# A change to a kernel

A Trainium2 kernel in raw Bass. Each change is traced through the code before it is run; then its result is given, and at the end why.

## The inputs

From the reference program:

~~~python
D_MODEL = 1024
BATCH = 1
SEQ = 256
DEPTH = 2
N_META = 16
BLOCK = 128
PAD = BLOCK - N_META
ROPE_THETA = 10000.0
NORM_EPS = 1e-6
MASK_VALUE = -1e30
MLA_HEADS = 8
MLA_Q_LORA = 256
MLA_KV_LORA = 128
MLA_NOPE = 64
MLA_ROPE = 32
MLA_V = 64
MLA_QK = MLA_NOPE + MLA_ROPE
SB_HEADS = 8
SB_HEAD_DIM = 64
DIFF_HEADS = 4
DIFF_HEAD_DIM = 64
DIFF_V_DIM = 2 * DIFF_HEAD_DIM
N_BRANCHES = 3
MLA_OUT = MLA_HEADS * MLA_V
SB_OUT = SB_HEADS * SB_HEAD_DIM
DIFF_QK = DIFF_HEADS * 2 * DIFF_HEAD_DIM
DIFF_OUT = DIFF_HEADS * DIFF_V_DIM
BRANCH_WIDTH = MLA_OUT + SB_OUT + DIFF_OUT
D_FF = 4 * D_MODEL
IN_SIZES = (MLA_Q_LORA, MLA_KV_LORA, MLA_ROPE,
            SB_OUT, SB_OUT, SB_OUT,
            DIFF_QK, DIFF_QK, DIFF_OUT,
            N_BRANCHES * D_MODEL)
IN_COLS = sum(IN_SIZES)
MOBA_HEAD_DIM = 128
MOBA_HEADS = D_MODEL // (2 * MOBA_HEAD_DIM)
MOBA_BLOCK = 256
MOBA_TOPK = 3
MOBA_QBLOCK = 32
GLA_DV = 128
GLA_HEADS = D_MODEL // (2 * GLA_DV)
GLA_DK = GLA_DV // 2
def setup_inputs(seed=0):
    out = dict(first_inputs(seed))
    for name, value in second_inputs(seed + 1).items():
        if name != "x":
            out[name + "_2"] = value
    return out
def setup_inputs(seed=0):
    import zlib
    import numpy as np
    out = dict(_drawn_inputs(seed))
    spreads = {}
    factors = {'mla_cq_norm_g': 8.0,
     'mla_ckv_norm_g': 6.136,
     'mla_q_norm_g': 8.0,
     'mla_k_norm_g': 7.693,
     'diff_q_norm_g': 3.447,
     'diff_k_norm_g': 3.57,
     'diff_out_norm_g': 3.11,
     'gate_b': 6.011,
     'rpe_bias_2': 10.772,
     'ev_gk_b_2': 8.0,
     'ev_norm_2': 27.923,
     'od_a_log_2': 3.989,
     'od_norm_2': 34.313}
    for name, (base, spread) in spreads.items():
        noise = np.random.default_rng([zlib.crc32(name.encode()), seed]).standard_normal(out[name].shape)
        drawn = base * np.exp(spread * noise) if base else spread * noise
        out[name] = __import__('jax').numpy.asarray(drawn.astype(out[name].dtype))
    for name, factor in factors.items():
        out[name] = (out[name] * factor).astype(out[name].dtype)
    return out
~~~

## The kernel

This version passes the check below. Parts that the changes do not touch are left out, as marked.

~~~python
import math
from contextlib import contextmanager
import numpy as np
import concourse.bass as bass
from concourse import mybir
F32 = mybir.dt.float32
ALU = mybir.AluOpType
ACT = mybir.ActivationFunctionType
AX = mybir.AxisListType.X
P = 128
D = 1024
DC = D // P
# ... lines 13 to 15 left out
DEPTH = 2
# ... lines 17 to 32 left out
CAP = 64
NOV = SEQ * TOPK // (CAP + 1) + 1
# ... lines 35 to 49 left out
def shape_constants():
# ... lines 51 to 88 left out
    c["before"] = i[:, None] < i[None]
# ... lines 90 to 94 left out
    at, out = 0, {}
# ... lines 96 to 99 left out
CONST_W = [("ident", P), ("ones", P), ("causal_add", SW), ("strict_neg", SW), ("strict_add", SW), ("scan_keep", SW),
           ("mla_cos", 48), ("mla_sin", 48), ("df_cos", 96), ("df_sin", 96), ("mb_add", 384), ("cum", P),
           ("chunk_ones", P), ("strictT", P), ("levelT", 6 * P), ("gla_causalT", CH), ("gla_keep", SEQ),
           ("bucket_rev", 512), ("before", P), ("iota", SEQ), ("token", 2), ("entry", NOV)]
# ... lines 104 to 111 left out
def dense_parts():
    def wide(name, index, c0, n, rows=D, step=256, r0=0):
        return [(name, index, r0, rows, c0 + s * step, step) for s in range(n)]
    parts = []
    for L in range(DEPTH):
# ... lines 117 to 128 left out
    shared = [wide(f"sh_w_{n}_2", L, 0, 1) if n != "down" else wide("sh_w_down_2", L, 0, 1, 256, D)
              for L in range(DEPTH) for n in ("gate", "up", "down")]
# ... lines 131 to 143 left out
        self.sem, self.n, self.known = nc.alloc_semaphore(name), 0, known.get(name, {})
        self.at, self.turns, self.loop = {}, {}, None
    def up(self, instruction, *what):
        instruction.then_inc(self.sem, 1)
        self.n += 1
        if what:
            self.at[what] = self.n
        return self.n
    def mark(self, *what):
        self.at[what] = self.n
# ... lines 154 to 158 left out
        what, i = self.loop
# ... lines 160 to 178 left out
def build(nc, io, out_ap, known):
    te, ve, ac, po, sp = nc.tensor, nc.vector, nc.scalar, nc.gpsimd, nc.sync
    sb = nc.alloc_sbuf_tensor
    PS = nc.alloc_psum_tensor("PS", [P, 8, 512], F32)
# ... lines 183 to 195 left out
    AR = sb("AR", [P, ARENA_N], F32)
# ... lines 197 to 233 left out
    def ps(*what):
        return PS[:, bank_of.get(what, 0), :]
    ident, ones = cst("ident"), cst("ones")
    ONE = EPSC[:, 2:3]
    S = SEQ
# ... lines 239 to 306 left out
    M_M8, M_RP, M_Y = ar.get(2, 8), ar.get(2, 72), ar.get(2, D)
# ... lines 308 to 311 left out
    M_HT, M_EX, M_XG, M_XT = ar.get(2, D), ar.get(2, 2, S), ar.get(DC, P), ar.get(D)
    M_PM, M_PWT, M_IW = ar.get(2, 2, CAP), ar.get(2, P), ar.get(NENT // 2 + 2, 3)
    M_IX = sb("IX", [P, 2], mybir.dt.uint32)
    M_NUM = ar.get(SEQ)
    tokens = [nc.dram_tensor(f"tokens{L}", (SEQ, D), F32, kind="Internal").ap() for L in range(DEPTH)]
    tokens_stored = [nc.alloc_semaphore(f"tokens_stored{L}") for L in range(DEPTH)]
    numbered = [nc.alloc_semaphore(f"numbered{L}") for L in range(DEPTH)]
    first_numbered = [nc.alloc_semaphore(f"first_numbered{L}") for L in range(DEPTH)]
    tokens_landed = [nc.alloc_semaphore(f"tokens_landed{L}") for L in range(DEPTH)]
    M_HB, M_YE, M_HM = ar.get(2, P), ar.get(2, 512), ar.get(256)
    M_MEM, M_ENT = ar.get(NOV, NE), ar.get(NOV)
    M_T1, M_FP, M_RP1, M_EID = ar.get(NOV, NE), ar.get(NE), ar.get(2, NE), ar.get(4 + NOV)
    B_GU, B_X, B_D = 4, 5, (6, 7)
# ... lines 325 to 329 left out
    def repeat(engine, done, n, *what):
        before = done.n
# ... lines 332 to 335 left out
        done.turns[what] = done.n - before
        if isinstance(n, int):
            done.n = before + n * done.turns[what]
    def tensor_program():
        PE, VE, AC = PES[0], VES[0], ACS[0]
# ... lines 341 to 344 left out
        def mm(out, lhsT, rhs, start=True, stop=True):
            return te.matmul(out, lhsT, rhs, start=start, stop=stop, skip_group_check=True)
# ... lines 347 to 349 left out
        def bank(what, *readers):
# ... lines 351 to 359 left out
            return PS[:, b, :]
# ... lines 361 to 374 left out
        def feature_steps(what, src, kc, width, n_slots, readers, fresh=None):
# ... lines 376 to 388 left out
        def token_steps(what, src, kc, tiles, n_slots, readers, step=256):
# ... lines 390 to 430 left out
        def first_layer(L):
# ... lines 432 to 568 left out
            with repeat(te, PE, 4, "ff1", L) as i:
                for s in range(4):
                    te.wait_ge(dense.ready[(n0 + s) % 4], 16 * ((n0 + s) // 4 + 1) + 16 * i)
                    slot = dense.slot(n0 + s, DC, 256)
                    for j in range(2):
                        b = 2 * s + j
                        te.wait_ge(VE.sem, VE.of("ff1 squared", L, b) - per + per * i)
                        if b == 2:
                            te.wait_ge(VE.sem, VE.of("ff1 ada", L) - per + per * i)
                            ada_sum(PS[:, b, T:T + 6], ("ff1 ada sums", L))
                        PE.up(sum_k(PS[:, b, lo:T], [slot[:, k, j * P:(j + 1) * P] for k in range(DC)],
# ... lines 580 to 588 left out
            with repeat(te, PE, 4, "ff2", L) as i:
                te.wait_ge(VE.sem, VE.of("ff2 added", L) - per + per * i)
                for s in range(4):
                    te.wait_ge(dense.ready[(n0 + s) % 4], 16 * ((n0 + s) // 4 + 1) + 16 * i)
                    slot = dense.slot(n0 + s, DC, 256)
                    for j in range(2):
                        for k in range(DC):
                            m = mm(PS[:, j, lo:T], slot[:, k, j * P:(j + 1) * P], F[:, 8 * s + k, lo:T],
                                   start=s == 0 and k == 0, stop=s == 3 and k == 7)
                    PE.up(m, "ff2 used", L, s)
                    if s == 0:
                        ada_sum(PS[:, 2, 0:6], ("ff2 ada sums", L))
# ... lines 601 to 799 left out
                        o = bank(("vn", t, r, q), VE)[r0:r0 + 64, :]
                        for h in range(4):
                            j = 4 * q + h
                            mm(o[:, h * P:(h + 1) * P], TT[:, j, r0:r0 + 64], VB[:, j, :], start=True, stop=False)
                            m = mm(o[:, h * P:(h + 1) * P], KCT[:, j, r0:r0 + 64], O_STATE[:, j, :], start=False, stop=True)
                        PE.up(m, "vn", t, r, q)
                    te.wait_ge(VE.sem, VE.of("vn", t, r, 1))
                    o = bank(("odd o", t, r), AC)
                    for j in range(8):
                        mm(o[:, j * CH:(j + 1) * CH], O_STATE[:, j, :], O_QC[:, j, t * P + r0:t * P + r0 + CH], start=True, stop=False)
                        m = mm(o[:, j * CH:(j + 1) * CH], VN[:, j, :], DT[:, j, r0:r0 + CH], start=False, stop=True)
                    PE.up(m, "odd o", t, r)
                    os = [bank(("kv", t, r, q), VE) for q in range(2)]
                    for j in range(8):
                        m = mm(os[j // 4][:, (j % 4) * P:(j % 4 + 1) * P], KEND[r0:r0 + 64, j, :], VN[r0:r0 + 64, j, :])
                    PE.up(m, "kv", t, r)
            run(norm_heads(("odd",), 2, [O_MIX[:, 0:4, :], O_MIX[:, 4:8, :]]))
            te.wait_ge(VE.sem, VE.of("odd mix"))
            layer_norm("odd ln", ("odd out",), feature_steps(("odd out",), O_MIX, DC, S, 4, lambda j: VE))
        def moe_layer(L):
            ring = experts[L]
            o = [bank(("router", L, t), AC) for t in range(2)]
            for k in range(DC):
                te.wait_ge(VE.sem, VE.of("moe h", L, k))
                for t in range(2):
                    m = mm(o[t][:, 0:NE], H[:, k, t * P:(t + 1) * P], RTR[:, L, k, :], start=k == 0, stop=k == DC - 1)
            PE.up(m, "router", L)
            held.extend((4, 5))
            for t in range(2):
                for q in range(2):
                    what = ("ht", L, t, q)
                    o = bank(what, AC)
                    for c in range(4):
                        m = transposed(o[:, c * P:(c + 1) * P], H[:, 4 * q + c, t * P:(t + 1) * P])
                    PE.up(m, *what)
            for bk in (4, 5):
                for done, label in owed[bk]:
                    te.wait_ge(done.sem, done.of(*label))
                owed[bk] = []
                slot = take(DC, 256)
                for f in range(2):
                    m = sum_k(PS[:, bk, f * S:(f + 1) * S], [slot[:, k, f * P:(f + 1) * P] for k in range(DC)],
                              [H[:, k, 0:S] for k in range(DC)])
                PE.up(m, "shared gate up", L, bk)
                used()
            te.wait_ge(VE.sem, VE.of("sel", L))
            o = bank(("ranks", L), VE)
            mm(o[:, 0:NE], cst("before"), M_SEL[:, 0, :])
            mm(o[:, NE:2 * NE], cst("before"), M_SEL[:, 1, :], stop=False)
            mm(o[:, NE:2 * NE], ones, M_SEL[:, 0, :], start=False)
            mm(o[:, 2 * NE:3 * NE], ones, M_SEL[:, 0, :], stop=False)
            PE.up(mm(o[:, 2 * NE:3 * NE], ones, M_SEL[:, 1, :], start=False), "ranks", L)
            held.clear()
            for b in range(8):
                for done, label in owed[b]:
                    te.wait_ge(done.sem, done.of(*label))
                owed[b] = []
            def numbers(p, *label):
                for t in range(2):
                    m = mm(PS[:, B_D[1], 0:3], M_PM[:, t], M_WA[:, t, bass.ds(p, 1), :], start=t == 0, stop=t == 1)
                PE.up(m, *label)
            te.wait_ge(VE.sem, VE.of("chosen 0", L))
            numbers(0, "numbers 0", L)
            te.wait_ge(VE.sem, VE.of("shared hidden", L))
            slot = take(2, D)
            for q in range(2):
                for t in range(2):
                    m = sum_k(PS[:, 2 * t + q, :], [M_EX[:, 1, k, t * P:(t + 1) * P] for k in range(2)],
                              [slot[:, k, 512 * q:512 * q + 512] for k in range(2)])
            PE.up(m, "shared down", L)
            used()
            def gather(half, what):
                for c in range(4):
                    m = transposed(PS[:, B_X, c * P:(c + 1) * P], M_XT[:, (4 * half + c) * P:(4 * half + c + 1) * P])
                PE.up(m, *what)
            def gate_up(slots, what):
                for g in range(2):
                    w = [slots(2 * g + e, DC, 256) for e in range(2)]
                    for k in range(DC):
                        for e in range(2):
# ... lines 880 to 893 stand in the diff
                PE.up(m, *what, q)
            def turn_hidden(what):
                for f in range(2):
                    m = transposed(PS[:, B_D[0], f * P:(f + 1) * P], M_HM[:, f * P:(f + 1) * P])
                PE.up(m, *what)
            def landed(first):
                def of(j, k, w):
                    te.wait_ge(*ring.landed(first + j))
                    return ring.slot(first + j, k, w)
                return of
            def landed_in(first, i):
                def of(j, k, w):
                    sem, count = ring.landed(first + j)
                    te.wait_ge(sem, count + 16 * i)
# ... lines 908 to 935 stand in the diff
            gather(0, ("first x0", L))
            te.wait_ge(AC.sem, AC.of("first x0", L))
            gather(1, ("first x1", L))
            static = lambda done, label: done.of(*label)
            pair(("pair", L, 0), 0, landed(0), 32, False, static)
            for p in range(1, STATIC):
                pair(("pair", L, p), p, landed(6 * p - 2), 16 * (p + 2), True, static)
            n0 = 6 * STATIC - 2
            with repeat(te, PE, NE // 2 - 1 - STATIC, "pairs", L) as i:
                pair(("pairs", L), i + STATIC, landed_in(n0, i), 16 * (STATIC + 2) + 16 * i, True,
                     lambda done, label: done.of(*label) + done.turns_of("pairs", L) * i)
            PE.mark("before more", L)
            turns = te.value_load(NTI[0:1, L:L + 1], min_val=1, max_val=1 + NOV // 2)
            with repeat(te, PE, turns, "more", L) as i:
                pair(("more", L), i + (NE // 2 - 1), landed_in(n0 + 6 * (NE // 2 - 1 - STATIC), i), 16 * (NE // 2 + 1) + 16 * i, True,
                     lambda done, label: done.of(*label) + done.turns_of("more", L) * i)
            te.wait_ge(VE.sem, VE.of("before more", L) + VE.turns_of("more", L) * turns)
            te.wait_ge(AC.sem, AC.of("before more", L) + AC.turns_of("more", L) * turns)
            return turns
        def moe_end(L, turns):
            ring = tails[L]
            def slots(j, k, w):
                te.wait_ge(ring[j], 16)
                return WM[:, 4 + j, 0:k * w].rearrange("p (k w) -> p k w", k=k)
            te.wait_ge(VE.sem, VE.of("last weights", L))
            w = [slots(e, 2, D) for e in range(2)]
            for q in range(2):
                for f in range(2):
                    for e in range(2):
                        m = mm(PS[e * CAP:(e + 1) * CAP, B_D[q], :], M_HB[:, f, e * CAP:(e + 1) * CAP],
                               w[e][:, f, 512 * q:512 * q + 512], start=f == 0, stop=f == 1)
                PE.up(m, "last down", L, q)
            te.wait_ge(tokens_landed[L], 16 * (NE // 2 + 1) + 16 * turns)
            for q in range(2):
                te.wait_ge(VE.sem, VE.of("last ye", L, q))
                for t in range(2):
                    m = mm(PS[:, 2 * t + q, :], M_PWT[:, t, :], M_YE[:, q, :], start=False, stop=False)
                PE.up(m, "summed", L, q)
            for b in range(8):
                owed[b] = []
            te.wait_ge(VE.sem, VE.of("y", L, 0))
            te.wait_ge(AC.sem, AC.of("y", L, 1))
            te.wait_ge(VE.sem, VE.of("y", L, 2))
            te.wait_ge(AC.sem, AC.of("y", L, 3))
            def y_turned():
                for c in range(DC):
                    o = bank(("yt", L, c), VE)
                    for t in range(2):
                        m = transposed(o[:, t * P:(t + 1) * P], M_Y[:, t, c * P:(c + 1) * P])
                    PE.up(m, "yt", L, c)
                    yield
            layer_norm(("ffn ln", L), ("yt", L), y_turned())
        te.wait_ge(first_loads, 64)
        te.wait_ge(VE.sem, VE.of("acc zeroed"))
        for L in range(DEPTH):
            first_layer(L)
        te.wait_ge(VE.sem, VE.of("ff2 ends", DEPTH - 1))
        ada_sum(PS[:, 0, 0:6], ("last ada sums",))
        te.wait_ge(VE.sem, VE.of("modulations"))
        te.wait_ge(later_loads, 64)
        even_mixer()
        turns = moe_layer(0)
        PE, VE, AC = PES[1], VES[1], ACS[1]
        moe_end(0, turns)
        odd_mixer()
        turns = moe_layer(1)
        PE, VE, AC = PES[2], VES[2], ACS[2]
        moe_end(1, turns)
    def vector_program():
        PE, VE, AC = PES[0], VES[0], ACS[0]
        def own():
            ve.wait_ge(VE.sem, VE.so_far())
        def copy(what, dst, src):
            ve.wait_ge(PE.sem, PE.of(*what))
            VE.up(ve.tensor_copy(dst, src), *what)
        def rms_apply(what, dst, src, n, width, gain):
            ve.wait_ge(AC.sem, AC.of(*what, "scale"))
            for j in range(n):
                VE.up(ve.scalar_tensor_tensor(dst[:, j, :], src[:, j, :], gain(j), ST[:, 0:width], ALU.mult, ALU.mult))
        def even_steps(what, n, dst):
# ... lines 1016 to 1025 left out
        def norm_rope(what, TMt, gain, d, nope, cos, sin, work, L):
# ... lines 1027 to 1037 left out
            x1, x2 = TMt[:, :, :, nope:nope + hf], TMt[:, :, :, nope + hf:d]
# ... lines 1039 to 1045 left out
            VE.up(ve.tensor_tensor(t4[0], x1, cb, ALU.mult))
            VE.up(ve.tensor_tensor(t4[1], x2, sbn, ALU.mult))
            VE.up(ve.tensor_tensor(t4[2], x1, sbn, ALU.mult))
            own()
            VE.up(ve.tensor_tensor(x1, t4[0], t4[1], ALU.subtract))
# ... lines 1051 to 1080 left out
        def first_layer(L):
# ... lines 1082 to 1228 left out
            with repeat(ve, VE, 4, "ff1", L) as i:
                for b in range(8):
# ... lines 1231 to 1233 left out
                    if b == 2:
                        ve.wait_ge(PE.sem, PE.of("ff1 ada sums", L) + PE.turns_of("ff1", L) * i)
                        VE.up(ada_out(PS[:, b, T:T + 6], bass.ds(i * 6 + 48 * L, 6)))
# ... lines 1237 to 1241 left out
            with repeat(ve, VE, 4, "ff2", L) as i:
                ve.wait_ge(PE.sem, PE.of("ff2 ada sums", L) + PE.turns_of("ff2", L) * i)
                VE.up(ada_out(PS[:, 2, 0:6], bass.ds(i * 6 + 48 * L + 24, 6)))
# ... lines 1245 to 1248 left out
                for j in range(2):
                    x = X[:, bass.ds(i * 2 + j, 1), lo:T]
                    VE.up(ve.tensor_tensor(x, x, PS[:, j:j + 1, lo:T], ALU.add), "ff2 added", L)
# ... lines 1252 to 1272 left out
        def layer_norm(what, finish):
            ve.wait_ge(PE.sem, PE.of(what, "sums"))
            own()
            for c in range(DC):
                VE.up(ve.scalar_tensor_tensor(X2[:, c, :], ps(what, "sums")[:, 0:S], -1.0 / D, X2[:, c, :], ALU.mult, ALU.add),
# ... lines 1278 to 1544 left out
        def moe_layer(L):
# ... lines 1546 to 1600 left out
            VE.up(ve.tensor_copy(M_CNT, ps("ranks", L)[:, 2 * NE:3 * NE]), "ranks", L)
            VE.up(ve.memset(M_ONES, 1.0))
            VE.up(ve.tensor_scalar(M_NUM, cst("iota"), -float(OUTSIDE), None, ALU.add))
            own()
            VE.up(ve.tensor_scalar(M_XE, M_CNT, float(CAP), None, ALU.is_gt))
            for q in (2, 3):
                VE.up(ve.tensor_scalar(M_FROM, M_CNT, float(q * CAP), None, ALU.is_gt))
                own()
                VE.up(ve.tensor_tensor(M_XE, M_XE, M_FROM, ALU.add))
                own()
            VE.up(ve.tensor_tensor_scan(M_FROM, M_ONES, M_XE, 0.0, ALU.mult, ALU.add))
            own()
            VE.up(ve.tensor_scalar(M_EVEN, cst("entry")[:, 0:NOV:2], M_FROM[:, NE - 1:NE], None, ALU.is_lt))
            own()
            VE.up(ve.tensor_reduce(M_NT[:, 0:1], M_EVEN, AX, ALU.add))
            own()
            VE.up(ve.tensor_scalar(M_NT[:, 1:2], M_NT[:, 0:1], 1.0, None, ALU.add))
            own()
            VE.up(ve.tensor_copy(NTI[:, L:L + 1], M_NT[:, 1:2]), "turns", L)
            def choose(p, *label):
                VE.up(ve.tensor_tensor(M_PM, cst("iota")[:, 0:CAP].unsqueeze(1).unsqueeze(1).broadcast_to([P, 2, 2, CAP]),
                                       M_RK[:, :, bass.ds(p * 2, 2)].unsqueeze(3).broadcast_to([P, 2, 2, CAP]), ALU.is_equal), *label)
            def numbers(p, column, made, *label):
                o = PS[:, B_D[1], 0:3]
                ve.tensor_scalar(M_IX[:, column:column + 1], o[:, 0:1], float(OUTSIDE), None, ALU.add).then_inc(made, 1)
                VE.up(ve.tensor_copy(M_IW[:, bass.ds(p, 1), :], o), *label)
            choose(0, "chosen 0", L)
            ex, hb = M_EX[:, 0], M_EX[:, 1]
            gp = PS[:, 4, :].rearrange("p (f s) -> p f s", f=2)
            up = PS[:, 5, :].rearrange("p (f s) -> p f s", f=2)
            ve.wait_ge(AC.sem, AC.of("shared sigmoid", L))
            VE.up(ve.tensor_tensor(ex, ex, gp, ALU.mult))
            own()
            ve.wait_ge(PE.sem, PE.of("shared gate up", L, 5))
            VE.up(ve.tensor_tensor(hb, ex, up, ALU.mult), "shared hidden", L)
            ve.wait_ge(PE.sem, PE.of("numbers 0", L))
            numbers(0, 0, first_numbered[L], "numbers 0", L)
            choose(1, "chosen 1", L)
            ve.wait_ge(PE.sem, PE.of("numbers 1", L))
            numbers(1, 1, first_numbered[L], "numbers 1", L)
            ent = cst("entry")
            grid = [P, NOV, NE]
            jb = ent.unsqueeze(2).broadcast_to(grid)
            def entries():
                VE.up(ve.tensor_tensor(M_FP, M_FROM, M_XE, ALU.subtract))
                VE.up(ve.tensor_scalar(M_RP1, rk, 1.0, None, ALU.add))
                VE.up(ve.tensor_tensor(M_MEM, jb, M_FROM.unsqueeze(1).broadcast_to(grid), ALU.is_lt))
                own()
                VE.up(ve.tensor_tensor(M_T1, jb, M_FP.unsqueeze(1).broadcast_to(grid), ALU.is_lt))
                own()
                VE.up(ve.tensor_tensor(M_MEM, M_MEM, M_T1, ALU.subtract))
                own()
                yield
                def of_entry(out, values):
                    VE.up(ve.tensor_tensor(M_T1, M_MEM, values.unsqueeze(1).broadcast_to(grid), ALU.mult))
                    own()
                    sums = M_T1 if len(out.shape) == 2 else M_T1.rearrange("p (a b) e -> p a b e", b=2)
                    VE.up(ve.tensor_reduce(out, sums, AX, ALU.add))
                    own()
                of_entry(M_ENT, M_FP)
                VE.up(ve.tensor_tensor(M_ENT, M_ENT, ent, ALU.subtract))
                own()
                VE.up(ve.tensor_scalar(M_ENT, M_ENT, -1.0, float(CAP), ALU.add, ALU.mult))
                yield
                for t in range(2):
                    more = M_RK[:, t, NE:NENT]
                    of_entry(more, M_RP1[:, t])
                    VE.up(ve.tensor_tensor(more, more, M_ENT, ALU.add))
                    own()
                    VE.up(ve.tensor_scalar(more, more, -1.0, None, ALU.add))
                    of_entry(M_WA[:, t, NE // 2:NENT // 2, 1:3], M_WT[:, t])
                    yield
                of_entry(M_EID[:, 4:4 + NOV], cst("iota")[:, 0:NE])
                for j in range(4):
                    VE.up(ve.memset(M_EID[:, j:j + 1], float(NE - 4 + j)))
                own()
                VE.up(ve.tensor_copy(EIDI[:, L, :], M_EID), "entries", L)
            def weights_turned(p):
                for q in range(2):
                    half = slice(CAP * q, CAP * q + CAP)
                    VE.up(ve.tensor_scalar(M_PWT[half].rearrange("p t s -> p (t s)"), M_NUM[half], M_IW[half, bass.ds(p, 1), 0],
                                           M_IW[half, bass.ds(p, 1), 1 + q], ALU.is_equal, ALU.mult))
            def pair(what, p, before, at):
                VE.at[what + ("numbers before",)] = VE.n
                if before:
                    ve.wait_ge(PE.sem, at(PE, what + ("added before",)))
                    weights_turned(p - 1)
                choose(p + 2, *what, "chosen")
                ve.wait_ge(AC.sem, at(AC, what + ("sigmoid",)))
                VE.up(ve.tensor_tensor(M_HM, M_HM, PS[:, B_GU, 0:256], ALU.mult))
                own()
                VE.up(ve.tensor_tensor(M_HM, M_HM, PS[:, B_GU, 256:512], ALU.mult), *what, "hidden")
                if before:
                    for q in range(2):
                        ve.wait_ge(PE.sem, at(PE, what + ("d", q)))
                        VE.up(ve.tensor_copy(M_YE[:, q, :], PS[:, B_D[q], :]), *what, "ye", q)
                ve.wait_ge(PE.sem, at(PE, what + ("numbers",)))
                numbers(p + 2, 0, numbered[L], *what, "numbers")
            static = lambda done, label: done.of(*label)
            own()
            more_entries = entries()
            for p in range(STATIC):
                pair(("pair", L, p), p, p > 0, static)
                own()
                advance(more_entries, 1)
            run(more_entries)
            own()
            with repeat(ve, VE, NE // 2 - 1 - STATIC, "pairs", L) as i:
                pair(("pairs", L), i + STATIC, True, lambda done, label: done.of(*label) + done.turns_of("pairs", L) * i)
            VE.mark("before more", L)
            turns = ve.value_load(NTI[0:1, L:L + 1], min_val=1, max_val=1 + NOV // 2)
            with repeat(ve, VE, turns, "more", L) as i:
                pair(("more", L), i + (NE // 2 - 1), True, lambda done, label: done.of(*label) + done.turns_of("more", L) * i)
            ve.wait_ge(PE.sem, PE.of("before more", L) + PE.turns_of("more", L) * turns)
            ve.wait_ge(AC.sem, AC.of("before more", L) + AC.turns_of("more", L) * turns)
            return lambda: weights_turned(turns + (NE // 2 - 2))
        def moe_end(L, last_weights):
            last_weights()
            VE.mark("last weights", L)
            for q in range(2):
                ve.wait_ge(PE.sem, PE.of("last down", L, q))
                VE.up(ve.tensor_copy(M_YE[:, q, :], PS[:, B_D[q], :]), "last ye", L, q)
            ve.wait_ge(PE.sem, PE.of("summed", L, 1))
            for t in range(2):
                VE.up(ve.tensor_copy(M_Y[:, t, 0:512], PS[:, 2 * t, :]), "y", L, 2 * t)
            for c in range(DC):
                ve.wait_ge(PE.sem, PE.of("yt", L, c))
                VE.up(ve.scalar_tensor_tensor(X2[:, c, :], ps("yt", L, c)[:, 0:S], MOD[:, L, 40 + c:41 + c], X2[:, c, :], ALU.mult, ALU.add),
                      "yt", L, c)
            if L < DEPTH - 1:
                layer_norm(("ffn ln", L), modulated(1, "odd h"))
                scaled_and_shifted("ffn", L)
            else:
                layer_norm(("ffn ln", L), lambda c: VE.up(
                    ve.tensor_scalar(X2[:, c, :], X2[:, c, :], col("ln_ffn_g_2", 8 * L + c), col("ln_ffn_b_2", 8 * L + c), ALU.mult, ALU.add),
                    "finished", c))
        ve.wait_ge(first_loads, 64)
        VE.up(ve.memset(EPSC[:, 0:1], EPS))
        VE.up(ve.memset(EPSC[:, 1:2], LN_EPS))
        VE.up(ve.memset(EPSC[:, 2:3], 1.0))
        VE.up(ve.memset(EPSC[:, 3:4], 0.0), "eps")
        ve.wait_ge(AC.sem, AC.of("c sigmoid"))
        c_in = COLS[:, COL_AT["c_2"][0]:COL_AT["c_2"][0] + DC]
        VE.up(ve.tensor_tensor(CA[:], CA[:], c_in, ALU.mult))
        VE.up(ve.memset(ACC, 0.0), "acc zeroed")
        own()
        for L in range(DEPTH):
            first_layer(L)
        ve.wait_ge(PE.sem, PE.of("last ada sums"))
        VE.up(ada_out(PS[:, 0, 0:6], slice(96, 102)))
        own()
        for L in range(DEPTH):
            for q in (1, 4):
                VE.up(ve.tensor_scalar(MOD[:, L, 8 * q:8 * q + 8], MOD[:, L, 8 * q:8 * q + 8], 1.0, None, ALU.add))
        ve.wait_ge(later_loads, 64)
        x_moved = AR[:, 0:DC * S].rearrange("p (a b) -> p a b", a=DC)
        VE.up(ve.tensor_copy(x_moved, X[:, :, META:T]))
        own()
        VE.up(ve.tensor_copy(X2, x_moved), "modulations")
        own()
        even_mixer()
        last_weights = moe_layer(0)
        PE, VE, AC = PES[1], VES[1], ACS[1]
        moe_end(0, last_weights)
        odd_mixer()
        last_weights = moe_layer(1)
        PE, VE, AC = PES[2], VES[2], ACS[2]
        moe_end(1, last_weights)
    def scalar_program():
        PE, VE, AC = PES[0], VES[0], ACS[0]
        Copy, Exp, Ln, Square, Abs, Sigmoid = ACT.Copy, ACT.Exp, ACT.Ln, ACT.Square, ACT.Abs, ACT.Sigmoid
        def own():
            if AC.n:
                ac.wait_ge(AC.sem, AC.so_far())
        def act(dst, src, f, bias=0.0, scale=1.0):
            return ac.activation(dst, src, f, bias=bias, scale=scale)
        def copy(what, dst, src):
            ac.wait_ge(PE.sem, PE.of(*what))
            AC.up(act(dst, src, Copy), *what)
        def inverse_root(what, sums, width, n):
            ac.wait_ge(PE.sem, PE.of(*sums))
# ... lines 1782 to 1799 left out
        def norm_rope(what, TMt, d, work, L, between=iter(())):
# ... lines 1801 to 1822 left out
        def first_layer(L):
# ... lines 1824 to 1827 left out
            inverse_root(("x", L), ("x square sums", L), T, D)
# ... lines 1829 to 1928 left out
            inverse_root(("x2", L), ("x2 square sums", L), T - lo, D)
            per = VE.turns_of("ff1", L)
            with repeat(ac, AC, 4, "ff1", L) as i:
                for b in range(8):
                    ac.wait_ge(PE.sem, PE.of("ff1", L, b) + PE.turns_of("ff1", L) * i)
                    ac.wait_ge(VE.sem, VE.of("ff1 squared", L, b) - per + per * i)
                    AC.up(act(RL[:, b:b + 1, lo:T], PS[:, b:b + 1, lo:T], ACT.Relu), "ff1 relu", L, b)
        def layer_norm(what):
# ... lines 1937 to 1940 left out
            AC.up(act(ST[:, 0:S], ps(what, "square sums")[:, 0:S], Ln, EPSC[:, 1:2], 1.0 / D), what, "square sums")
# ... lines 1942 to 2070 left out
        def moe_layer(L):
# ... lines 2072 to 2079 left out
            AC.up(act(M_EX[:, 0], PS[:, 4, :].rearrange("p (f s) -> p f s", f=2), Sigmoid), "shared sigmoid", L)
            def x_half(half, label, count):
                ac.wait_ge(PE.sem, count)
                AC.up(act(M_XG[:, 4 * half:4 * half + 4, :], PS[:, B_X, :].rearrange("p (c s) -> p c s", c=4), Copy), *label)
            x_half(0, ("first x0", L), PE.of("first x0", L))
            x_half(1, ("first x1", L), PE.of("first x1", L))
            def pair(what, at):
                AC.at[what + ("x1 read before",)] = AC.n - (0 if what == ("pair", L, 0) else 1)
                AC.at[what + ("turned before",)] = AC.n
                ac.wait_ge(PE.sem, at(PE, what + ("gu", 1)))
                AC.up(act(M_HM, PS[:, B_GU, 0:256], Sigmoid), *what, "sigmoid")
                x_half(0, what + ("x0",), at(PE, what + ("x0",)))
                x_half(1, what + ("x1",), at(PE, what + ("x1",)))
                ac.wait_ge(PE.sem, at(PE, what + ("hb",)))
                AC.up(act(M_HB, PS[:, B_D[0], 0:2 * P].rearrange("p (f s) -> p f s", f=2), Copy), *what, "hb")
# ... lines 2095 to 2099 left out
            AC.mark("before more", L)
# ... lines 2101 to 2104 left out
            ac.wait_ge(PE.sem, PE.of("before more", L) + PE.turns_of("more", L) * turns)
            ac.wait_ge(VE.sem, VE.of("before more", L) + VE.turns_of("more", L) * turns)
        def moe_end(L):
            ac.wait_ge(PE.sem, PE.of("summed", L, 1))
            for t in range(2):
                AC.up(act(M_Y[:, t, 512:1024], PS[:, 2 * t + 1, :], Copy), "y", L, 2 * t + 1)
# ... lines 2111 to 2126 left out
        for L in range(DEPTH):
# ... lines 2128 to 2131 left out
        PE, VE, AC = PES[1], VES[1], ACS[1]
# ... lines 2133 to 2135 left out
        PE, VE, AC = PES[2], VES[2], ACS[2]
        moe_end(1)
    def gpsimd_program():
        PE, VE, AC = PES[0], VES[0], ACS[0]
        for L in range(DEPTH):
# ... lines 2141 to 2156 left out
        def moe_layer(L):
# ... lines 2158 to 2164 left out
            def fetch(column):
                po.indirect_dma_start(M_XT, None, tokens[L],
                                      bass.IndirectOffsetOnAxis(M_IX[:, column:column + 1], 0), bounds_check=SEQ - 1,
                                      oob_is_err=False).then_inc(tokens_landed[L], 16)
            def numbers_made():
                po.wait_ge(numbered[L], 1)
                po.sem_clear(numbered[L])
# ... lines 2172 to 2174 left out
            po.wait_ge(PE.sem, PE.of("first x1", L))
# ... lines 2176 to 2184 left out
        for L in range(DEPTH):
# ... lines 2186 to 2273 left out
        for L in range(DEPTH):
# ... lines 2275 to 2297 left out
def kernel(**inputs):
# ... lines 2299 to 2310 left out
    arrays["experts"] = np.stack([[[slot_of(get[f"moe_w_{n}_2"][L, e]) for n in ("gate", "up", "down")] for e in range(NE)]
# ... lines 2312 to 2324 left out
    return np.ascontiguousarray(y.transpose(2, 1, 0).reshape(1, SEQ, D))
~~~

## The check

Each version is built for the chip and then run in the instruction-level simulator with its race detector on. The run must end, and the outputs must be finite and agree with the reference within bounds. A version can fail by a data race, a semaphore race, a deadlock, NaN or inf, wrong values, a read of memory that it has not written, or a refusal by the build. The simulator fills memory that was never written with NaN and refuses most reads of bytes that still belong to an earlier tile. The race detector takes semaphore waits and drains, with what follows from them, as order. Queue order serves between TensorE's matmuls and transposes, except in the row-tile case below; on another engine it does not order a compute instruction's write after an earlier compute instruction's read, whatever the distance. It also counts as data races, when nothing orders them, two engines on one PSUM bank and 32-partition quadrant, reads included; two matmuls from different row tiles of one tiling mode into one bank and quadrant; and two Pool instructions in which different Q7 cores both read or both write the same 16 partitions, the cores being counted from each operand's start partition. A wait on an engine's compute instruction covers its earlier compute instructions. Most reads of SBUF or PSUM bytes last written under another tensor's name are refused, padding included.

## Change 1, to the kernel above

~~~diff
--- before.py
+++ after.py
@@ -880,14 +880,12 @@
                             m = mm(PS[e * CAP:(e + 1) * CAP, B_GU, g * 256:(g + 1) * 256], M_XG[:, k, e * CAP:(e + 1) * CAP],
                                    w[e][:, k, :], start=k == 0, stop=k == DC - 1)
                     PE.up(m, *what, g)
-            def down(slots, what):
-                w = [slots(e, 2, D) for e in range(2)]
-                for q in range(2):
-                    for f in range(2):
-                        for e in range(2):
-                            m = mm(PS[e * CAP:(e + 1) * CAP, B_D[q], :], M_HB[:, f, e * CAP:(e + 1) * CAP],
-                                   w[e][:, f, 512 * q:512 * q + 512], start=f == 0, stop=f == 1)
-                    PE.up(m, *what, q)
+            def down(q, w, what):
+                for f in range(2):
+                    for e in range(2):
+                        m = mm(PS[e * CAP:(e + 1) * CAP, B_D[q], :], M_HB[:, f, e * CAP:(e + 1) * CAP],
+                               w[e][:, f, 512 * q:512 * q + 512], start=f == 0, stop=f == 1)
+                PE.up(m, *what, q)
             def add_up(q, what):
                 for t in range(2):
                     m = mm(PS[:, 2 * t + q, :], M_PWT[:, t, :], M_YE[:, q, :], start=False, stop=False)
@@ -908,28 +906,30 @@
                     return ring.slot(first + j, k, w)
                 return of
             def pair(what, p, slots, landings, before, at):
-                PE.at[what + ("added before",)] = PE.n - 1
+                PE.at[what + ("added before",)] = PE.n
                 te.wait_ge(AC.sem, at(AC, what + ("x1 read before",)))
                 gate_up(lambda j, k, w: slots(j, k, w), what + ("gu",))
+                te.wait_ge(tokens_landed[L], landings)
+                gather(0, what + ("x0",))
+                w = [slots(4 + e, 2, D) for e in range(2)] if before else None
                 if before:
                     te.wait_ge(AC.sem, at(AC, what + ("turned before",)))
+                    down(0, w, what + ("d",))
+                te.wait_ge(AC.sem, at(AC, what + ("x0",)))
+                gather(1, what + ("x1",))
+                if before:
                     te.wait_ge(VE.sem, at(VE, what + ("numbers before",)))
-                    down(lambda j, k, w: slots(4 + j, k, w), what + ("d",))
-                te.wait_ge(tokens_landed[L], landings)
-                gather(0, what + ("x0",))
-                if before:
+                    down(1, w, what + ("d",))
                     te.wait_ge(VE.sem, at(VE, what + ("ye", 0)))
                     add_up(0, what + ("added",))
-                te.wait_ge(AC.sem, at(AC, what + ("x0",)))
-                gather(1, what + ("x1",))
+                te.wait_ge(VE.sem, at(VE, what + ("hidden",)))
+                turn_hidden(what + ("hb",))
                 te.wait_ge(VE.sem, at(VE, what + ("chosen",)))
                 if before:
                     te.wait_ge(VE.sem, at(VE, what + ("ye", 1)))
                 numbers(p + 2, *what, "numbers")
                 if before:
                     add_up(1, what + ("added",))
-                te.wait_ge(VE.sem, at(VE, what + ("hidden",)))
-                turn_hidden(what + ("hb",))
             te.wait_ge(VE.sem, VE.of("chosen 1", L))
             numbers(1, "numbers 1", L)
             te.wait_ge(tokens_landed[L], 16)
~~~

### Trace

1. The hunks in order.
   - Hunk 1: `down` handles one `q` per call and takes ready-made `w`. It reads M_HB and writes bank `B_D[q]` (6 or 7). Label `*what, q` is kept.
   - Hunk 2a: "added before" becomes `PE.n` instead of `PE.n - 1`.
   - Hunk 2b: the `tokens_landed` wait and `gather(0)` (M_XT to bank 5) move ahead of `down`.
   - Hunk 2c: `w` is fetched once, then "turned before" is awaited and `down(0)` runs.
   - Hunk 2d: after AC "x0" comes `gather(1)`, then "numbers before", `down(1)`, "ye" 0 and `add_up(0)` (banks 0, 2).
   - Hunk 2e: the "hidden" wait and `turn_hidden` (M_HM to bank 6) come before `numbers` (bank 7) and `add_up(1)` (banks 1, 3).

2. New PE order with `before`: gu0, gu1, x0, d0, x1, d1, added0, hb, numbers, added1. That is ten increments, and the old order also had ten. Without `before` it is gu0, gu1, x0, x1, hb, numbers: six, also unchanged. So `turns_of` keeps its value. VectorE, ScalarE and Pool waits go by label. Labels `what + ("d", q)` still match the vector wait `at(PE, what + ("d", q))`.

3. Does "added before" cover enough? The old last instruction was hb, so n-1 meant added1. Now added1 is last, so n means added1.
   - Pair 1: n is pair 0's numbers, which is the last read of M_PM. `choose(3)` then overwrites M_PM safely.
   - Pair 2: n is pair 1's added1, so M_PWT and both halves of M_YE are free before `weights_turned(1)` and the ye copies.
   - Loop "pairs", i=0: n is the last static pair's added1. At i=k, `+ turns_of * i` lands on added1 of trip k-1. The "more" loop works alike from its start.
   
   M_PM: numbers precedes added1 on PE, and a wait covers earlier instructions. With the old -1 this order would have released M_PWT one step early; the edit matches the reorder.

4. Bank 6 now goes d0, VectorE ye0 read, hb transpose, ScalarE hb read, next pair's d0.
   - d0 against the previous hb read: `te.wait_ge(AC.sem, at(AC, what + ("turned before",)))` stands before `down(0`. AC.n at pair start is the previous hb. Closed.
   - hb against this pair's ye0 read: `te.wait_ge(VE.sem, at(VE, what + ("ye", 0)))` stands before `add_up(0`, hence before `turn_hidden`. Closed.
   - VectorE ye0 against ScalarE reads: ye0 waits for d0, which waited for the prior ScalarE hb. This pair's hb read waits for PE hb, which waited for ye0. There is no shared-bank overlap of the two readers.
   - Pair 0 has no ye0. Its hb is the first pair use, after all `owed` waits.

5. Bank 7 goes d1, ye1 read, numbers, VectorE numbers read, next d1. The "numbers before" wait was held ahead of both downs and now only precedes `down(1`. Does d0 need it? d0 writes bank 6, and VectorE's numbers read `PS[:, B_D[1], 0:3]`, bank 7. The only VectorE reader of bank 6 is ye0, awaited a pair earlier. PE numbers waits for "ye" 1 when `before`. In pair 0 it waits for "chosen", which comes after VectorE's `numbers(1, 1, ...)` read in VectorE program order. Closed.

6. Bank 5: x0 overwrites what ScalarE's x1 read in the previous pair. `te.wait_ge(AC.sem, at(AC, what + ("x1 read before",)))` is at the pair's head. ScalarE order is sigmoid, x0, x1, hb, so n-1 is x1; for pair 0 n itself is "first x1". x1 waits for AC "x0". Closed.

7. Bank 4: next gu0 and gu1 overwrite what sigmoid and VectorE's two multiplies read. PE waited for "hidden" in the previous pair, and hidden itself waited for sigmoid. The wait is earlier in the pair than before but still ahead of the next pair.

8. M_HB: ScalarE hb writes it while down reads it. PE hb follows d0 and d1 in PE order; the Trainium skill page on PSUM says matmuls start and complete in program order, so PE hb's count covers both reads. Next pair's d0 waits for "turned before" and d1 follows it. M_HM: ScalarE sigmoid overwrites after gu1, which follows the previous PE hb. M_XG: ScalarE x0 follows PE x0, which comes after gu1. All three close on those waits.

9. M_YE and M_PWT reads: `add_up(0)` waits for ye0, later on VectorE than `weights_turned(p - 1)`, so both operands are covered. `add_up(1)` follows the "ye" 1 wait. `numbers` reads M_PM after "chosen" and M_WA, whose added columns come from entries made earlier on VectorE, before the choose of the same pair that needs them.
   
   Accumulation in banks 0 to 3 keeps `start=False`, so nothing clears the bits. `down(0)` and `down(1)` use separate banks, with start at f==0 for each 64-row half; the halves are different quadrants. Transposes between them touch bank 5 only.

10. Deadlock question, pair p. PE waits on AC x1 of p-1, gate and up weights, landings, down weights, AC hb of p-1, AC x0, VE numbers of p-1, ye0, hidden, chosen, ye1.
    - AC x0 needs sigmoid (gu1, done) and PE x0 (done).
    - ye0 sits after chosen and hidden on VectorE and needs sigmoid and d0: done.
    - ye1 needs d1, issued before PE waits on it.
    - VectorE's first wait is the previous pair's added1, which closes with nothing from this pair.
    
    No cycle among the three engines. The landings wait now precedes d0. The fetch for pair p+1 is fed by VectorE's numbers of p-1 and, so far as printed, a PE x1. The Pool loop and the weight-load waits are left out; no printed line makes that fetch depend on d of the same pair.

11. `numbered` and M_IX: VectorE's next write and increment follow PE numbers of p, which follows the `tokens_landed` wait (16·(p+2); p=1 gives 48). That landing implies the previous fetch read M_IX. PE waits for it earlier than before, so the chain stays. The clear lies in `numbers_made`, whose place before the fetch is in the left-out lines; the edge from landing to next increment is unchanged.

12. Weights: `w = [slots(4 + e, 2, D) ...]` emits the same two landing waits, now once before d0. Slot indices 4 and 5 are unchanged, and d1 remains the last reader under label ("d", 1). The refill waits are left out, but a wait on that label covers both downs. `None` for pair 0 is never indexed.

13. After the loops, PE waits for full VectorE and ScalarE counts before "last down", and VectorE waits for the full PE count before `weights_turned`. Added1 being last is thus covered, and so is M_HB from the final ScalarE hb.

14. Nothing found fails. The riskiest new access is `turn_hidden` into bank 6 right after VectorE's ye0 read; it is closed by the ("ye", 0) wait before `add_up(0)`. Next is `down(0)` ahead of "numbers before", closed by bank 6 differing from bank 7. The remaining doubt lies in the left-out Pool and load waits. The forecast is a pass.

Verdict before the run: it passes the check (chance of passing: 93 in 100).

### Result

The version passed the check. It also gave the right result on a Trainium2 chip.

## Why change 1 passed

A near version failed with a data race:

~~~text
RaceCondition: Single-core race (core 0)
WRITE(AR) without proper synchronization with prior op READ(AR) which is PE instruction #3680, but this WRITE is only synchronized with PE instructions through #3679. The current op is SDMA packets on SWDGE queue 0 (qPoolDynamic) engines 0,1,2,3,4,5,6,7,8,9,10,11,12,13,14,15 (#13 on engine 0).
Prior Instruction I-3866 :  PE Matmult wait:S[ac_done0]>=515 out=[dt.float32@PS_set+2560:[[4096, 128], [1, 128]]] in=[dt.float32@CST_set:[[5050, 128], [1, 128]], dt.float32@AR_set+8242:[[19608, 128], [1, 128]]] start_tensor_calc=True stop_tensor_calc=True is_transpose=True tile_size=(128, 128) tile_position=(0, 0) 
[cut]
~~~

From that version to this one:

~~~diff
--- before.py
+++ after.py
@@ -912,6 +912,4 @@
                 te.wait_ge(tokens_landed[L], landings)
                 gather(0, what + ("x0",))
-                te.wait_ge(VE.sem, at(VE, what + ("chosen",)))
-                numbers(p + 2, *what, "numbers")
                 w = [slots(4 + e, 2, D) for e in range(2)] if before else None
                 if before:
@@ -921,5 +919,5 @@
                 gather(1, what + ("x1",))
                 if before:
-                    te.wait_ge(VE.sem, at(VE, what + ("numbers",)))
+                    te.wait_ge(VE.sem, at(VE, what + ("numbers before",)))
                     down(1, w, what + ("d",))
                     te.wait_ge(VE.sem, at(VE, what + ("ye", 0)))
@@ -927,6 +925,9 @@
                 te.wait_ge(VE.sem, at(VE, what + ("hidden",)))
                 turn_hidden(what + ("hb",))
+                te.wait_ge(VE.sem, at(VE, what + ("chosen",)))
                 if before:
                     te.wait_ge(VE.sem, at(VE, what + ("ye", 1)))
+                numbers(p + 2, *what, "numbers")
+                if before:
                     add_up(1, what + ("added",))
             te.wait_ge(VE.sem, VE.of("chosen 1", L))
@@ -1681,4 +1682,5 @@
                                            M_IW[half, bass.ds(p, 1), 1 + q], ALU.is_equal, ALU.mult))
             def pair(what, p, before, at):
+                VE.at[what + ("numbers before",)] = VE.n
                 if before:
                     ve.wait_ge(PE.sem, at(PE, what + ("added before",)))
@@ -1689,10 +1691,10 @@
                 own()
                 VE.up(ve.tensor_tensor(M_HM, M_HM, PS[:, B_GU, 256:512], ALU.mult), *what, "hidden")
-                ve.wait_ge(PE.sem, at(PE, what + ("numbers",)))
-                numbers(p + 2, 0, numbered[L], *what, "numbers")
                 if before:
                     for q in range(2):
                         ve.wait_ge(PE.sem, at(PE, what + ("d", q)))
                         VE.up(ve.tensor_copy(M_YE[:, q, :], PS[:, B_D[q], :]), *what, "ye", q)
+                ve.wait_ge(PE.sem, at(PE, what + ("numbers",)))
+                numbers(p + 2, 0, numbered[L], *what, "numbers")
             static = lambda done, label: done.of(*label)
             own()
~~~

The place most easily broken is the reuse of M_XT. Both `gather` calls transpose from it, and Pool's `fetch` then overwrites it by indirect DMA. Its printed gate is `po.wait_ge(numbered[L], 1)`. VectorE raises `numbered[L]` only after `ve.wait_ge(PE.sem, at(PE, what + ("numbers",)))`.

TensorE now issues `gather(1, what + ("x1",))` before `numbers(p + 2, *what, "numbers")`. The check's rule that a wait covers earlier instructions of that engine therefore orders both gathers before the fetch. The completed read is real order too: the skill page on PSUM says matmuls start and complete in program order.

The near version issued `numbers` between the two gathers, and VectorE answered it before the "ye" copies. Its message shows a SWDGE write to AR against PE instruction #3680. That is a transpose into PS+2560, which is 5 × 512, bank 5, and it waits on `ac_done0`. This fits the first transpose of `gather(1)`, after its wait for AC "x0". Synchronization ended at #3679. That the instruction before is the last matmul of `numbers`, as in pair 0 where no `down` intervenes, is likely; the message does not name it. Moving `numbers` behind `gather(1)` closes this in every pair. The run of this version confirms the simulator result, and the chip run gave right values.

The trace in hindsight. The forecast was right. Steps 3 to 8 closed the "added before" count, banks 4 to 7, M_HB and M_HM with printed lines. The deciding edge, `gather(1)` before `numbers` before the Pool fetch, was never tested for M_XT. Step 11 followed that chain only for M_IX, and step 14 called `turn_hidden` the riskiest access. Step 10 rested on left-out Pool lines for "so far as printed, a PE x1", since only the wait on "first x1" is printed. Step 12 left the weight refill waits open, and step 9 did not show when the added columns are made. The pass settles these doubts for the simulated run.

To carry over. When TensorE steps are reordered around one whose completion lets another engine start a DMA, list every read of the DMA's destination and check that each is issued before that step or is covered by another wait ahead of the DMA.
